# A change to a kernel

A Trainium2 kernel in Tile for eight cores. Each change is traced through the code before it is run; then its result is given, and at the end why.

## The inputs

From the reference program:

~~~python
D_MODEL = 1024
BATCH = 1
SEQ = 512
DEPTH = 1
N_BRANCH = 3
POOL_WINDOWS = (2, 4, 8, 16)
POOL_WIDTH = D_MODEL // 2
POOL_GROUP = POOL_WIDTH // len(POOL_WINDOWS)
CONV_WIDTH = D_MODEL // 2
CONV_K = 3
HEAD_DIM = 64
ATTN_GROUPS = ((128, 1), (512, 4), (2048, 16))
HEADS_PER_GROUP = 4
N_HEADS = HEADS_PER_GROUP * len(ATTN_GROUPS)
ATTN_WIDTH = N_HEADS * HEAD_DIM
ATTN_OUT = HEADS_PER_GROUP * HEAD_DIM
ATTN_BLOCK = 128
D_FF = 4 * D_MODEL
EPS = 1e-6
MASK_VALUE = -1e30
OFF_POOL = 0
OFF_CONV_B = OFF_POOL + POOL_WIDTH
OFF_CONV_C = OFF_CONV_B + CONV_WIDTH
OFF_CONV_X = OFF_CONV_C + CONV_WIDTH
OFF_Q = OFF_CONV_X + CONV_WIDTH
OFF_K = OFF_Q + ATTN_WIDTH
OFF_V = OFF_K + ATTN_WIDTH
OFF_GATE = OFF_V + ATTN_WIDTH
IN_COLS = OFF_GATE + N_BRANCH * D_MODEL
kernel_name = "hybrid_pool_conv_dilated_attn_block"
_drawn_inputs = setup_float32
def setup_float32(seed: int = 0) -> dict:
    key = jax.random.key(0)
    ks = jax.random.split(key, 17)
    L, D = DEPTH, D_MODEL
    def nrm(k, shape, fan_in):
        return jax.random.normal(k, shape, jnp.float32) * (fan_in ** -0.5)
    def gain(k, shape):
        return 1.0 + 0.02 * jax.random.normal(k, shape, jnp.float32)
    return {
        "x": jax.random.normal(ks[0], (BATCH, SEQ, D), jnp.float32),
        "norm_mix": gain(ks[1], (L, D)),
        "w_in": nrm(ks[2], (L, D, IN_COLS), D),
        "b_gate": 0.01 * jax.random.normal(ks[3], (L, N_BRANCH * D), jnp.float32),
        "pool_mix": nrm(ks[4], (L, len(POOL_WINDOWS), POOL_GROUP, POOL_GROUP), POOL_GROUP),
        "pool_scale": gain(ks[5], (L, POOL_WIDTH)),
        "conv_w": nrm(ks[6], (L, CONV_K, CONV_WIDTH), CONV_K),
        "q_gain": gain(ks[7], (L, HEAD_DIM)),
        "k_gain": gain(ks[8], (L, HEAD_DIM)),
        "w_pool_up": nrm(ks[9], (L, POOL_WIDTH, D), POOL_WIDTH),
        "w_conv_out": nrm(ks[10], (L, CONV_WIDTH, D), CONV_WIDTH),
        "w_attn_up": nrm(ks[11], (L, ATTN_OUT, D), ATTN_OUT),
        "w_o": nrm(ks[12], (L, D, D), D),
        "norm_mlp": gain(ks[13], (L, D)),
        "w_ff1": nrm(ks[14], (L, D, D_FF), D),
        "w_ff2": nrm(ks[15], (L, D_FF, D), D_FF),
    }
def setup_float32(seed=0):
    import zlib
    import numpy as np
    out = dict(_drawn_inputs(seed))
    spreads = {}
    factors = {'norm_mix': 2.752,
     'b_gate': 21.853,
     'pool_scale': 28.255,
     'q_gain': 30.061,
     'k_gain': 30.652,
     'norm_mlp': 12.317}
    for name, (base, spread) in spreads.items():
        noise = np.random.default_rng([zlib.crc32(name.encode()), seed]).standard_normal(out[name].shape)
        drawn = base * np.exp(spread * noise) if base else spread * noise
        out[name] = __import__('jax').numpy.asarray(drawn.astype(out[name].dtype))
    for name, factor in factors.items():
        out[name] = (out[name] * factor).astype(out[name].dtype)
    return out
def setup_inputs():
    return {k: jnp.asarray(v).astype(jnp.bfloat16) for k, v in setup_float32(0).items()}
~~~

## The kernel

This version passes the check below. Lines that stand in the diff are not repeated here, as marked.

~~~python
import ml_dtypes
import numpy as np
import concourse.bass as bass
from concourse import mybir
BF = mybir.dt.bfloat16
F32 = mybir.dt.float32
ALU = mybir.AluOpType
AF = mybir.ActivationFunctionType
AX = mybir.AxisListType
ET = mybir.EngineType
GROUPS = [list(range(8))]
ALL = ("core_a", "core_b", "hbm")
NEG = -1e30
EPS = 1e-6
def input_shard_spec():
    return {
        "conv_w": (None, None, ALL),
        "w_pool_up": (None, None, ALL),
        "w_conv_out": (None, None, ALL),
        "w_attn_up": (None, None, ALL),
        "w_o": (None, None, ALL),
        "w_ff1": (None, None, ALL),
        "w_ff2": (None, ALL, None),
    }
def _constants():
    bf = ml_dtypes.bfloat16
    ident = np.eye(128, dtype=np.float32)
    l = np.arange(128)
    dl = l[:, None] - l[None, :]
    def m0(drho):
        rel = 4 * dl + drho
        return np.where((rel >= 0) & (rel <= 128), 0.0, NEG)
    own = np.stack([np.stack([m0(r - rk) for rk in range(2)], 1) for r in range(2)], 1)
    oth = np.stack(
        [np.stack([np.stack([m0(2 * p - 2 * (1 - p) + r - rk) for rk in range(2)], 1) for r in range(2)], 1) for p in range(2)], 0
    )
    m1 = np.where(dl >= 0, 0.0, NEG)
    m2 = np.where((dl >= 0) & (dl % 4 == 0), 0.0, NEG)
    stat = np.concatenate([2 * ident, m1, m2, own.reshape(128, 512)], 1)
    band = np.zeros((4, 128, 288), np.float32)
    for g in range(4):
        w = 2 ** (g + 1)
        s = np.arange(128)[:, None]
        t = np.arange(144)[None, :]
        inw = (t - s >= 0) & (t - s < w)
        first = inw / np.minimum(t + 1, w)
        rest = inw / w
        d = (t == s) * 1.0
        band[g, :, :144] = first - d
        band[g, :, 144:] = rest - d
    sel = np.zeros((128, 16), np.float32)
    sel[np.arange(128), np.arange(128) % 16] = 1.0
    return ident.astype(bf), stat.astype(bf), oth.reshape(2, 128, 512).astype(bf), band.astype(bf), sel.astype(bf)
def kernel(tc, ins, outs):
    nc = tc.nc
    out = outs[0]
    c_id, c_stat, c_oth, c_band, c_sel = (nc.inline_tensor(a, name=f"const{i}") for i, a in enumerate(_constants()))
    with (
        tc.sbuf_pool(name="w", bufs=1) as wp,
        tc.sbuf_pool(name="work", bufs=2) as sp,
        tc.psum_pool(name="mm", bufs=4) as pm,
        tc.psum_pool(name="tp", bufs=2) as pt,
        tc.psum_pool(name="sc", bufs=1) as ps,
    ):
        manual = tc.manual_schedule(engines={ET.PE, ET.Activation, ET.DVE, ET.Pool, ET.SP})
        manual.__enter__()
# ... lines 67 to 73 stand in the diff
        nc.vector.memset(epst[:], EPS)
        scr = wp.tile([128, 1], F32, name="scr")
        nc.scalar.activation(scr[:], epst[:], AF.Sqrt)
        xr = ins["x"][0].rearrange("(l rho) d -> rho l d", rho=4)
        x_t = {}
        for r in range(2):
            for p in range(2):
                x_t[r, p] = wp.tile([128, 1024], BF, name=f"x{r}{p}")
                nc.sync.dma_start(out=x_t[r, p][:], in_=xr[2 * p + r])
        pid = nc.sync.partition_id()
        wiq = ins["w_in"][0].rearrange("(a p) n -> p a n", p=128)
        j = pid // 2
        par = pid % 2
        wq = wp.tile([128, 8, 9, 64], BF, name="wq")
        wcb = wp.tile([128, 8, 2, 64], BF, name="wcb")
        wxp = wp.tile([128, 8, 2, 64], BF, name="wxp")
        def head(base, g, slot):
# ... lines 91 to 97 stand in the diff
        nc.sync.dma_start(out=stat[:], in_=c_stat[:, :])
        ident2 = stat[:, 0:128]
        oth = wp.tile([128, 512], BF, name="oth")
        nc.sync.dma_start(out=oth[:], in_=c_oth[bass.ds(par, 1)].rearrange("o p f -> (o p) f"))
        nc.sync.dma_start(out=wxp[:, :, 0, :], in_=wiq[:, :, bass.ds(1536 + pid * 64, 64)])
        nc.sync.dma_start(out=wxp[:, :, 1, :], in_=wiq[:, :, bass.ds(pid * 64, 64)])
        nc.sync.dma_start(out=wcb[:, :, 0, :], in_=wiq[:, :, bass.ds(1024 + pid * 64, 64)])
        nc.sync.dma_start(out=wcb[:, :, 1, :], in_=wiq[:, :, bass.ds(512 + pid * 64, 64)])
        for base, g, slot in ((3584, 0, 6), (3584, 1, 7), (3584, 2, 8)):
            head(base, g, slot)
        band = wp.tile([128, 288], BF, name="band")
        nc.sync.dma_start(out=band[:], in_=c_band[bass.ds(j, 1)].rearrange("o p f -> (o p) f"))
        wg = wp.tile([128, 3, 8, 128], BF, name="wg")
        for e in range(3):
            nc.sync.dma_start(out=wg[:, e], in_=wiq[:, :, bass.ds(4352 + e * 1024 + pid * 128, 128)])
        mix = wp.tile([128, 4, 128], BF, name="mix")
        nc.sync.dma_start(out=mix[:], in_=ins["pool_mix"][0].rearrange("g c d -> c g d"))
        pup = wp.tile([128, 4, 128], BF, name="pup")
        nc.sync.dma_start(out=pup[:], in_=ins["w_pool_up"][0].rearrange("(g p) n -> p g n", p=128))
        wpc = wp.tile([128, 8, 128], BF, name="wpc")
        nc.sync.dma_start(out=wpc[64:128], in_=ins["w_conv_out"][0].rearrange("(a p) n -> p a n", p=64))
        wat = wp.tile([64, 4, 128], BF, name="wat")
        nc.sync.dma_start(out=wat[:], in_=ins["w_attn_up"][0].rearrange("(a p) n -> p a n", p=64))
        wo = wp.tile([128, 8, 128], BF, name="wo")
        nc.sync.dma_start(out=wo[:], in_=ins["w_o"][0].rearrange("(a p) n -> p a n", p=128))
        vec = wp.tile([32, 128], BF, name="vec")
        nc.gpsimd.memset(vec[:], 0.0)
        pid_g = nc.gpsimd.partition_id()
        for h in range(2):
            nc.gpsimd.dma_start(out=vec[26:27, 64 * h : 64 * h + 64], in_=ins["q_gain"][:, :])
            nc.gpsimd.dma_start(out=vec[27:28, 64 * h : 64 * h + 64], in_=ins["k_gain"][:, :])
        nc.gpsimd.dma_start(out=vec[16:20, :], in_=ins["pool_scale"][0].rearrange("(a p) -> a p", p=128))
        nc.gpsimd.dma_start(out=vec[23:26, 0:64], in_=ins["conv_w"][0])
        nmlp = ins["norm_mlp"][0].rearrange("(a p) -> a p", p=128)
        nc.gpsimd.dma_start(out=vec[8:9, :], in_=nmlp[bass.ds(pid_g, 1), :])
        bg = ins["b_gate"][0].rearrange("(e n) -> e n", e=3)
        nc.gpsimd.dma_start(out=vec[20:23, :], in_=bg[:, bass.ds(pid_g * 128, 128)])
        pid_v = nc.vector.partition_id()
        par_v = pid_v % 2
        pid_t = nc.tensor.partition_id()
        par_t = pid_t % 2
        ones = wp.tile([128, 1], BF, name="ones")
        nc.vector.memset(ones[:], 1.0)
        onesf = wp.tile([128, 128], F32, name="onesf")
        nc.vector.memset(onesf[:], 1.0)
        ue = wp.tile([64, 6, 128], BF, name="ue")
        nc.vector.memset(ue[:, 0:2, 0:1], 0.0)
        w1 = [wp.tile([128, 8, 256], BF, name=f"w1{h}") for h in range(2)]
        w1s = ins["w_ff1"][0].rearrange("(a p) n -> p a n", p=128)
        w2 = wp.tile([128, 4, 1024], BF, name="w2")
        w2s = ins["w_ff2"][0].rearrange("(a p) n -> p a n", p=128)
        sel = wp.tile([128, 16], BF, name="sel")
        def late(dst, src, mark):
            nc.gpsimd.memset(mark, 0.0)
            nc.sync.dma_start(out=dst, in_=src)
        pcs = [wp.tile([128, 256], BF, name=f"pcs{r}") for r in range(2)]
        pca = [wp.tile([128, 8, 256], BF, name=f"pca{r}") for r in range(2)]
        ys = [wp.tile([64, 128], BF, name=f"ys{r}") for r in range(2)]
        ya = [wp.tile([64, 8, 128], BF, name=f"ya{r}") for r in range(2)]
        ms = [wp.tile([128, 256], BF, name=f"ms{r}") for r in range(2)]
        ma = [wp.tile([128, 8, 256], BF, name=f"ma{r}") for r in range(2)]
        x1s = [wp.tile([128, 256], BF, name=f"x1s{r}") for r in range(2)]
        x1g = [wp.tile([128, 256], BF, name=f"x1g{r}") for r in range(2)]
# ... lines 161 to 172 stand in the diff
                n = cc.remote_dma_broadcast_einops(dst, src, remote_sem=s, **kw)
                cc.wait_inc(s, n, acquire=[dst])
# ... lines 175 to 181 stand in the diff
            gmix = wp.tile([128, 8], F32, name="gmix")
            nc.vector.tensor_copy(gmix[:], vnp[:])
            hT = [wp.tile([128, 8, 2, 128], BF, name=f"hT{r}") for r in range(2)]
            ss4 = wp.tile([128, 2, 2], F32, name="ss4")
            for r in range(2):
                for p in range(2):
# ... lines 188 to 197 stand in the diff
            nc.scalar.activation(rt4[:], ms4[:], AF.Sqrt)
# ... lines 199 to 267 stand in the diff
                        mm(
                            t[:, 256 * i : 256 * i + 256], lhsT=w(k), rhs=hT[r][:, k].rearrange("p a b -> p (a b)"),
                            start=k == 0 and i == 0, stop=k == 7 and i == len(rs) - 1, skip_group_check=True,
                        )
            def nat(ap):
                return ap.rearrange("c (l p r) -> c r p l", p=2, r=2)
            def tok(ap):
                return ap.rearrange("c (r p l) -> c r p l", p=2, r=2)
            def flat(ap):
# ... lines 277 to 303 stand in the diff
                mm(s[:, 0:256], lhsT=ident[:], rhs=stat[:, 384 + 256 * r : 640 + 256 * r], start=True, stop=False, skip_group_check=True)
                mm(s[:, 256:512], lhsT=ident[:], rhs=oth[:, 256 * r : 256 * r + 256], start=False, stop=False, skip_group_check=True)
# ... lines 306 to 314 stand in the diff
                den[r] = sp.tile([128, 1], F32, name="den")
                nc.scalar.activation(pr[r][:], s[:, 0:768], AF.Exp, bias=nm[:], accum_out=den[r][:])
            pn = {}
            def scale(r):
                rd = sp.tile([128, 1], F32, name="rd")
                nc.vector.reciprocal(rd[:], den[r][:])
                pn[r] = sp.tile([128, 768], BF, name="pn")
                nc.vector.tensor_scalar(pn[r][:], pr[r][:], rd[:], None, ALU.mult)
            def turn(r):
                tpp = pt.tile([128, 6, 128], BF, name="tpp", tag="tp")
                for i in range(6):
                    nc.tensor.transpose(tpp[:, i, :], pn[r][:, 128 * i : 128 * i + 128], ident[:])
                pT[r] = sp.tile([128, 6, 128], BF, name="pT")
                nc.vector.tensor_copy(pT[r][:], tpp[:])
            def weigh(r):
                yp = pm.tile([64, 128], F32, name="yp", tag="mm")
                vs = [v0[:, 0, 0], v0[:, 0, 1], v0[:, 1, 0], v0[:, 1, 1], v12[:, r, 0], v12[:, r, 1]]
                for i in range(6):
                    mm(yp[:], lhsT=vs[i], rhs=pT[r][:, i, :], start=i == 0, stop=i == 5)
                nc.scalar.copy(ys[r][:], yp[:])
# ... lines 335 to 341 stand in the diff
            xs = wp.tile([64, 512], BF, name="xs")
            nc.vector.tensor_tensor(xs[:], zxp[0:64], rxb[0:64], ALU.mult)
            zcb = pm.tile([128, 512], F32, name="z", tag="mm")
            zmm(zcb, wc, (0, 1), range(0, 3))
            scale(0)
            masks(1)
            scores(1)
            turn(0)
            zmm(zcb, wc, (0, 1), range(3, 8))
            cbn = wp.tile([128, 512], BF, name="cbn")
            nc.vector.tensor_tensor(cbn[:], zcb[:], rxb[:], ALU.mult)
            scale(1)
            for r in range(2):
                b = pm.tile([128, 3, 64], F32, name="qv", tag="mm")
                for k in range(8):
                    mm(b[:], lhsT=own(r, k, 0), rhs=wq[:, k, 6:9, :], start=k == 0, stop=k == 7)
                nc.scalar.activation(v12[:, r], b[:, 1:3], AF.Copy, scale=rxo[:, r : r + 1])
                nc.scalar.activation(v0[:, 0, r], b[:, 0], AF.Copy, scale=rxo[:, r : r + 1])
            tu = pt.tile([128, 4, 64], BF, name="tu", tag="tp")
            for i in range(4):
                nc.tensor.transpose(tu[:, i, :], up[:, 128 * i : 128 * i + 128], ident[0:64, 0:64])
            ut = wp.tile([128, 4, 64], BF, name="ut")
            nc.scalar.copy(ut[:], tu[:])
            o = pm.tile([128, 2, 64], F32, name="qvo", tag="mm")
            for r in range(2):
                for k in range(8):
                    mm(o[:, r], lhsT=own(r, k, 1), rhs=wq[:, k, 6, :], start=k == 0 and r == 0, stop=k == 7 and r == 1, skip_group_check=True)
            for r in range(2):
                nc.scalar.activation(v0[:, 1, r], o[:, r], AF.Copy, scale=rxo[:, 2 + r : 3 + r])
            nc.vector.tensor_tensor(
                ue[:, 2:6].rearrange("c (p r) l -> c r p l", r=2), tok(cbn[0:64]), tok(xs[:]), ALU.mult
            )
            nc.vector.tensor_copy(ue[:, 0:2, 1:128], ue[:, 4:6, 0:127])
            turn(1)
            bgh = wp.tile([128, 3], F32, name="bgh")
            nc.vector.tensor_scalar(bgh[:], vt[:, 20:23], 0.5, None, ALU.mult)
            ghalf = wp.tile([128, 1], F32, name="ghalf")
            nc.vector.tensor_scalar(ghalf[:], vt[:, 8:9], 0.5, None, ALU.mult)
            weigh(0)
            pd = pm.tile([64, 512], F32, name="pd", tag="mm")
            for i in range(4):
                n = 144 if i < 3 else 128
                bo = 0 if i == 0 else 144
                mm(
                    pd[:, 128 * i : 128 * i + n], lhsT=ut[:, i, :], rhs=band[:, bo : bo + n],
                    start=i == 0, stop=i == 3, skip_group_check=True,
                )
            weigh(1)
            for r in range(2):
                nc.scalar.copy(pcs[r][0:64].rearrange("c (p l) -> c p l", p=2), nat(pd[:])[:, r])
            cv = wp.tile([64, 3, 4, 128], BF, name="cv")
            for i in range(3):
                nc.vector.tensor_scalar(cv[:, i], ue[:, i : i + 4], vt[0:64, 23 + i : 24 + i], None, ALU.mult)
            nc.vector.tensor_tensor(cv[:, 1], cv[:, 1], cv[:, 0], ALU.add)
            nc.vector.tensor_tensor(cv[:, 2], cv[:, 2], cv[:, 1], ALU.add)
            for r in range(2):
                nc.vector.tensor_tensor(
                    pcs[r][64:128].rearrange("c (p l) -> c p l", p=2), cv[:, 2].rearrange("c (p r) l -> c r p l", r=2)[:, r],
                    tok(cbn[64:128])[:, r], ALU.mult,
                )
                send(pca[r][:], pcs[r][:], **AG)
            tg = {}
            def gate(r, e):
                c = slice(256 * r, 256 * r + 256)
                z = pm.tile([128, 256], F32, name="zg", tag="mm")
                zmm(z, lambda k: wg[:, e, k], (r,), range(8))
                zn = sp.tile([128, 256], F32, name="zn")
                nc.vector.tensor_tensor(zn[:], z[:], rxb[:, c], ALU.mult)
                tg[r, e] = sp.tile([128, 256], BF, name=f"tg{e}")
                nc.scalar.activation(tg[r, e][:], zn[:], AF.Tanh, bias=bgh[:, e : e + 1], scale=0.5)
            def branches(r):
                zp = pm.tile([128, 256], F32, name="zp", tag="mm")
                zc = pm.tile([128, 256], F32, name="zc", tag="mm")
                for R in range(8):
                    mm(zp[:], lhsT=wpc[0:64, R, :], rhs=pca[r][0:64, R, :], start=R == 0, stop=R == 7)
                    mm(zc[:], lhsT=wpc[64:128, R, :], rhs=pca[r][64:128, R, :], start=R == 0, stop=R == 7)
                mp = sp.tile([128, 256], BF, name="mp")
                mc = sp.tile([128, 256], BF, name="mc")
                mpc = sp.tile([128, 256], BF, name="mpc")
                nc.vector.scalar_tensor_tensor(mp[:], tg[r, 0][:], 1.0, zp[:], ALU.add, ALU.mult)
                nc.vector.scalar_tensor_tensor(mc[:], tg[r, 1][:], 1.0, zc[:], ALU.add, ALU.mult)
                nc.vector.tensor_tensor(mpc[:], mp[:], mc[:], ALU.add)
                za = pm.tile([128, 256], F32, name="za", tag="mm")
                for i in range(4):
                    mm(za[:], lhsT=wat[:, i, :], rhs=ya[r][:, 2 * i : 2 * i + 2, :], start=i == 0, stop=i == 3)
                mat = sp.tile([128, 256], BF, name="mat")
# ... lines 428 to 434 stand in the diff
                for p in range(2):
                    mm(
                        zo[:, 128 * p : 128 * p + 128], lhsT=x_t[r, p][:, bass.ds(pid_t * 128, 128)], rhs=ident2,
                        start=p == 0, stop=False, skip_group_check=True,
                    )
            def outproj(r):
                zo = zo_t[r]
                for R in range(8):
                    mm(zo[:], lhsT=wo[:, R, :], rhs=ma[r][:, R, :], start=False, stop=R == 7, skip_group_check=True)
                nc.scalar.activation(x1g[r][:], zo[:], AF.Copy, scale=ghalf[:])
                send(x1a[r][:], x1g[r][:], **AG)
                nc.vector.tensor_scalar(x1s[r][:], zo[:], 0.5, None, ALU.mult)
            sqx = wp.tile([128, 512], BF, name="sqx")
            def squares(r):
                nc.vector.tensor_tensor(sqx[:, 256 * r : 256 * r + 256], x1s[r][:], x1s[r][:], ALU.mult)
            def owncols(r):
# ... lines 451 to 457 stand in the diff
            for g in range(4):
                nc.tensor.transpose(tm[:, g, :], mix[:, g, :], ident[:])
            mT = wp.tile([128, 4, 128], BF, name="mT")
            nc.scalar.copy(mT[:], tm[:])
            pus = wp.tile([128, 4, 128], BF, name="pus")
            nc.vector.tensor_tensor(pus[:], pup[:], vt[:, 16:20].unsqueeze(2).to_broadcast([128, 4, 128]), ALU.mult)
            gate(1, 0)
            for h in range(2):
                wps = pm.tile([64, 4, 128], F32, name="wps", tag="mm")
                for i in range(4):
                    R = 4 * h + i
                    mm(
                        wps[:, i, :], lhsT=mT[:, R // 2, 64 * (R % 2) : 64 * (R % 2) + 64], rhs=pus[:, R // 2, :], start=i == 0, stop=i == 3, skip_group_check=True
                    )
                nc.scalar.copy(wpc[0:64, 4 * h : 4 * h + 4], wps[:])
            branches(0)
            late(w1[0][:], w1s[:, :, 0:256], w1[0][0:1, 0, 0:1])
            gate(1, 1)
            gate(1, 2)
            residual(0)
            branches(1)
            outproj(0)
            late(w1[1][:], w1s[:, :, 256:512], w1[1][0:1, 0, 0:1])
            squares(0)
            residual(1)
            owncols(0)
            outproj(1)
            for h in range(2):
                late(w2[:, 2 * h : 2 * h + 2], w2s[:, 2 * h : 2 * h + 2], w2[0:1, 2 * h, 0:1])
            nc.sync.dma_start(out=sel[:], in_=c_sel[:, :])
            squares(1)
            hid = [wp.tile([128, 4, 256], BF, name=f"hid{r}") for r in range(2)]
            r2 = wp.tile([128, 4], F32, name="r2")
            def ff1(r, ms_):
                for m in ms_:
                    f = pm.tile([128, 256], F32, name="f", tag="mm")
                    for R in range(8):
                        mm(f[:], lhsT=w1[m // 2][:, R, 128 * (m % 2) : 128 * (m % 2) + 128], rhs=x1a[r][:, R, :], start=R == 0, stop=R == 7)
                    rl = sp.tile([128, 256], BF, name="rl")
                    nc.scalar.activation(rl[:], f[:], AF.Relu)
                    nc.vector.tensor_tensor(hid[r][:, m], rl[:], rl[:], ALU.mult)
            def rowsums():
                pss = pt.tile([128, 4], F32, name="pss", tag="tp")
                for t in range(4):
                    mm(pss[:, t : t + 1], lhsT=sqx[:, 128 * t : 128 * t + 128], rhs=ones[:], start=t == 0, stop=t == 3, skip_group_check=True)
                nc.vector.tensor_copy(sss[:], pss[:])
                send(ssa[:], sss[:], **AG)
            def rowscale():
                ssr = wp.tile([128, 4], F32, name="ssr")
# ... lines 507 to 553 stand in the diff
~~~

## The check

Each version is built for the chip and then run in the instruction-level simulator with its race detector on. The run must end, and the outputs must be finite and agree with the reference within bounds. A version can fail by a data race, a semaphore race, a deadlock, NaN or inf, wrong values, a read of memory that it has not written, or a refusal by the build. The simulator fills memory that was never written with NaN and refuses most reads of bytes that still belong to an earlier tile. Tile gives a tile its slot at its first write; tiles of one tag take their slots in the order in which the code first writes them, while other ready work may be reordered; a deadlock over slots is found when the kernel is built.

## Change 1, to the kernel above

~~~diff
--- before.py
+++ after.py
@@ -67,7 +67,7 @@
         ident = wp.tile([128, 128], BF, name="ident")
         nc.scalar.dma_start(out=ident[:], in_=c_id[:, :])
         vnm = wp.tile([8, 128], BF, name="vnm")
-        nc.scalar.dma_start(out=vnm[:], in_=ins["norm_mix"][0].rearrange("(a p) -> a p", p=128))
+        nc.gpsimd.dma_start(out=vnm[:], in_=ins["norm_mix"][0].rearrange("(a p) -> a p", p=128))
         warm = wp.tile([128, 512], BF, name="warm")
         nc.vector.memset(warm[:], 0.0)
         epst = wp.tile([128, 1], F32, name="epst")
@@ -91,7 +91,7 @@
             off = base + g * 256 + j * 64
             nc.sync.dma_start(out=wq[:, :, slot, :], in_=wiq[:, :, bass.ds(off, 64)])
         for base, g, slot in (
-            (2816, 0, 0), (2816, 1, 1), (2048, 0, 2), (2048, 1, 3), (2048, 2, 4), (2816, 2, 5),
+            (2816, 0, 0), (2816, 1, 1), (2816, 2, 2), (2048, 0, 3), (2048, 1, 4), (2048, 2, 5),
         ):
             head(base, g, slot)
         stat = wp.tile([128, 896], BF, name="stat")
@@ -161,12 +161,15 @@
         x1a = [wp.tile([128, 8, 256], BF, name=f"x1a{r}") for r in range(2)]
         sss = wp.tile([128, 4], F32, name="sss")
         ssa = wp.tile([128, 8, 4], F32, name="ssa")
-        part = [wp.tile([128, 1024], BF, name=f"part{t}") for t in range(4)]
-        rsi = [wp.tile([128, 1024], BF, name=f"rsi{t}") for t in range(4)]
-        fin = [wp.tile([16, 1024], BF, name=f"fin{t}") for t in range(4)]
-        fo = [wp.tile([128, 1024], BF, name=f"fo{t}") for t in range(4)]
-        shared = [*pca, *ya, *ma, *x1a, ssa, *rsi, *fo]
-        with tc.collective(replica_groups=GROUPS, shared_outs=[t[:] for t in shared], sems=17) as cc:
+        part = [[wp.tile([128, 512], BF, name=f"part{t}{h}") for h in range(2)] for t in range(4)]
+        rsi = [[wp.tile([128, 512], BF, name=f"rsi{t}{h}") for h in range(2)] for t in range(4)]
+        fin = [[wp.tile([16, 512], BF, name=f"fin{t}{h}") for h in range(2)] for t in range(4)]
+        fo = [[wp.tile([128, 512], BF, name=f"fo{t}{h}") for h in range(2)] for t in range(4)]
+        xpad = [wp.tile([128, 1024], BF, name=f"xpad{t}") for t in range(4)]
+        for t in range(4):
+            nc.gpsimd.memset(xpad[t][:], 0.0)
+        shared = [*pca, *ya, *ma, *x1a, ssa, *sum(rsi, []), *sum(fo, [])]
+        with tc.collective(replica_groups=GROUPS, shared_outs=[t[:] for t in shared], sems=25) as cc:
             sems = iter(cc.sems)
             def send(dst, src, **kw):
                 s = next(sems)
@@ -175,7 +178,7 @@
             AG = dict(repeat="R p f -> S p R f")
             mm = nc.tensor.matmul
             wps0 = pm.tile([128, 512], F32, name="wps0", tag="mm")
-            for i in range(5):
+            for i in range(3):
                 mm(wps0[:], lhsT=warm[:, 0:128], rhs=warm[:], start=True, stop=True, skip_group_check=True)
             vnp = pt.tile([128, 8], BF, name="vnp", tag="tp")
             nc.tensor.transpose(vnp[:], vnm[:], ident[0:8, 0:8])
@@ -188,10 +191,16 @@
                     x = x_t[r, p]
                     sq = sp.tile([128, 1024], BF, name="sq")
                     nc.scalar.activation(sq[:], x[:], AF.Square, accum_out=ss4[:, p, r : r + 1])
+            for r in range(2):
+                n = 8 if r == 0 else 6
+                for p in range(2):
+                    x = x_t[r, p]
                     tp = pt.tile([128, 8, 128], BF, name="tp", tag="tp")
                     for k in range(8):
                         nc.tensor.transpose(tp[:, k, :], x[:, 128 * k : 128 * k + 128], ident[:])
-                    nc.vector.tensor_tensor(hT[r][:, :, p, :], tp[:], gmix[:].unsqueeze(2).to_broadcast([128, 8, 128]), ALU.mult)
+                    nc.vector.tensor_tensor(hT[r][:, 0:n, p, :], tp[:, 0:n], gmix[:, 0:n].unsqueeze(2).to_broadcast([128, n, 128]), ALU.mult)
+                    for k in range(n, 8):
+                        nc.scalar.activation(hT[r][:, k, p, :], tp[:, k], AF.Copy, scale=gmix[:, k : k + 1])
             ms4 = wp.tile([128, 4], F32, name="ms4")
             nc.vector.tensor_scalar(ms4[:], ss4[:].rearrange("p a b -> p (a b)"), 1.0 / 1024, EPS, ALU.mult, ALU.add)
             rt4 = wp.tile([128, 4], F32, name="rt4")
@@ -199,69 +208,80 @@
             ebo = wp.tile([128, 4], F32, name="ebo")
             rxo = wp.tile([128, 4], F32, name="rxo")
             rx4 = wp.tile([128, 4], F32, name="rx4")
+            rxh = wp.tile([128, 2, 4], BF, name="rxh")
             for q in range(2):
                 off = (par_v if q == 0 else 1 - par_v) * 2
                 nc.vector.tensor_scalar(ebo[:, 2 * q : 2 * q + 2], ms4[:, bass.ds(off, 2)], EPS, None, ALU.mult)
             nc.vector.reciprocal(rx4[:], rt4[:])
-            for q in range(2):
-                off = (par_v if q == 0 else 1 - par_v) * 2
-                nc.vector.tensor_copy(rxo[:, 2 * q : 2 * q + 2], rx4[:, bass.ds(off, 2)])
-            eb8 = wp.tile([128, 8], F32, name="eb8")
-            for r in range(2):
-                nc.vector.tensor_copy(eb8[:, 3 * r : 3 * r + 3], ebo[:, r : r + 1].to_broadcast([128, 3]))
-            nc.vector.tensor_copy(eb8[:, 6:8], ebo[:, 2:4])
-            dg = []
-            for r in range(2):
-                for p in range(2):
-                    d = wp.tile([128, 128], F32, name=f"dg{r}{p}")
-                    nc.gpsimd.tensor_scalar(d[:], ident[:], rx4[:, 2 * p + r : 2 * p + r + 1], 1.0, ALU.mult, ALU.mult)
-                    dg.append(d)
             def own(r, k, q):
                 flat = hT[r][:].rearrange("p a b f -> p (a b f)")
                 off = par_t * 128 + k * 256 if q == 0 else (1 - par_t) * 128 + k * 256
                 return flat[:, bass.ds(off, 128)]
             v0 = wp.tile([128, 2, 2, 64], BF, name="v0")
             v12 = wp.tile([128, 2, 2, 64], BF, name="v12")
-            k0T = wp.tile([64, 2, 2, 128], BF, name="k0T")
-            kT = [wp.tile([128, 2, 128], BF, name=f"kT{r}") for r in range(2)]
-            qT = [wp.tile([128, 2, 128], BF, name=f"qT{r}") for r in range(2)]
             def rms(dst, src, n, bias):
                 sq = sp.tile([128, n, 64], F32, name=f"qsq{n}")
                 nc.scalar.activation(sq[:], src, AF.Square)
                 ss = sp.tile([128, n], F32, name=f"qss{n}")
                 nc.vector.tensor_reduce(ss[:], sq[:], AX.X, ALU.add)
-                nc.vector.scalar_tensor_tensor(ss[:], ss[:], 1.0 / 64, bias, ALU.mult, ALU.add)
-                nc.scalar.activation(ss[:], ss[:], AF.Sqrt)
+                for lo, hi, b in bias:
+                    nc.scalar.activation(ss[:, lo:hi], ss[:, lo:hi], AF.Sqrt, bias=ebo[:, b : b + 1], scale=1.0 / 64)
                 rn = sp.tile([128, n], F32, name=f"qrn{n}")
                 nc.vector.reciprocal(rn[:], ss[:])
                 nc.vector.tensor_tensor(dst, src, rn[:].unsqueeze(2).to_broadcast([128, n, 64]), ALU.mult)
-            qa = pm.tile([128, 8, 64], F32, name="qa", tag="mm")
-            na = wp.tile([128, 8, 64], BF, name="na")
-            nb = [wp.tile([128, 3, 64], BF, name=f"nb{r}") for r in range(2)]
-            for r in range(2):
+            nk = [wp.tile([128, 3, 64], BF, name=f"nk{r}") for r in range(2)]
+            nq = [wp.tile([128, 3, 64], BF, name=f"nq{r}") for r in range(2)]
+            no = wp.tile([128, 2, 64], BF, name="no")
+            for r in range(2):
+                qk = pm.tile([128, 3, 64], F32, name="qk", tag="mm")
                 for k in range(8):
-                    mm(qa[:, 3 * r : 3 * r + 3], lhsT=own(r, k, 0), rhs=wq[:, k, 0:3, :], start=k == 0 and r == 0, stop=k == 7, skip_group_check=True)
+                    mm(qk[:], lhsT=own(r, k, 0), rhs=wq[:, k, 0:3, :], start=k == 0, stop=k == 7)
+                rms(nk[r][:], qk[:], 3, [(0, 3, r)])
+            qo = pm.tile([128, 2, 64], F32, name="qo", tag="mm")
             for r in range(2):
                 for k in range(8):
-                    mm(qa[:, 6 + r], lhsT=own(r, k, 1), rhs=wq[:, k, 0, :], start=False, stop=k == 7, skip_group_check=True)
-            rms(na[:], qa[:], 8, eb8[:])
+                    mm(qo[:, r], lhsT=own(r, k, 1), rhs=wq[:, k, 0, :], start=k == 0 and r == 0, stop=k == 7, skip_group_check=True)
             vps = pt.tile([128, 32], BF, name="vps", tag="tp")
             nc.tensor.transpose(vps[:], vec[:], ident[0:32, 0:32])
             vt = wp.tile([128, 32], F32, name="vt")
             nc.vector.tensor_copy(vt[:], vps[:])
+            rms(no[:], qo[:], 2, [(0, 1, 2), (1, 2, 3)])
             gain = wp.tile([128, 1], F32, name="gain")
             nc.vector.scalar_tensor_tensor(gain[:], vt[:, 26:27], 0.125, vt[:, 27:28], ALU.mult, ALU.mult)
-            rxb = wp.tile([128, 512], F32, name="rxb")
-            rxp = pt.tile([128, 512], F32, name="rxp", tag="tp")
-            for i in range(4):
-                mm(rxp[:, 128 * i : 128 * i + 128], lhsT=onesf[:], rhs=dg[i][:], start=i == 0, stop=i == 3, skip_group_check=True)
-            nc.scalar.copy(rxb[:], rxp[:])
+            kall = wp.tile([128, 6, 128], BF, name="kall")
+            qall = [wp.tile([128, 2, 128], BF, name=f"qall{r}") for r in range(2)]
+            qq = []
             for r in range(2):
                 qb = pm.tile([128, 3, 64], F32, name="qb", tag="mm")
                 for k in range(8):
                     mm(qb[:], lhsT=own(r, k, 0), rhs=wq[:, k, 3:6, :], start=k == 0, stop=k == 7)
-                rms(nb[r][:], qb[:], 3, eb8[:, 3 * r : 3 * r + 3])
+                qq.append(qb)
+            rms(nq[0][:], qq[0][:], 3, [(0, 3, 0)])
+            tk = pt.tile([128, 6, 128], BF, name="tk", tag="tp")
+            for r in range(2):
+                nc.tensor.transpose(tk[:, r], nk[r][:, 0:2].rearrange("p a b -> p (a b)"), ident[:])
+                nc.tensor.transpose(tk[0:64, 4 + r], nk[r][:, 2], ident[:])
+            for r in range(2):
+                nc.tensor.transpose(tk[0:64, 2 + r], no[:, r], ident[:])
+            nc.vector.tensor_scalar(kall[:, 0:2], tk[:, 0:2], gain[:], None, ALU.mult)
+            nc.vector.tensor_scalar(kall[0:64, 2:6], tk[0:64, 2:6], gain[0:64], None, ALU.mult)
+            rms(nq[1][:], qq[1][:], 3, [(0, 3, 1)])
             nc.scalar.activation(scr[:], epst[:], AF.Exp)
+            nc.vector.tensor_copy(rxh[:, 0], rx4[:])
+            nc.vector.tensor_tensor(rxh[:, 1], rx4[:], rxh[:, 0], ALU.subtract)
+            for q in range(2):
+                off = (par_v if q == 0 else 1 - par_v) * 2
+                nc.vector.tensor_copy(rxo[:, 2 * q : 2 * q + 2], rx4[:, bass.ds(off, 2)])
+            rxb = wp.tile([128, 512], F32, name="rxb")
+            rxp = pm.tile([128, 512], F32, name="rxp", tag="mm")
+            def rowscales():
+                for r in range(2):
+                    for p in range(2):
+                        c = 256 * r + 128 * p
+                        for h in range(2):
+                            mm(rxp[:, c : c + 128], lhsT=rxh[:, h, 2 * p + r : 2 * p + r + 1].to_broadcast([128, 128]), rhs=ident[:],
+                               start=r + p + h == 0, stop=r + p + h == 3, skip_group_check=True)
+                nc.scalar.copy(rxb[:], rxp[:])
             def zmm(t, w, rs, ks):
                 for k in ks:
                     for i, r in enumerate(rs):
@@ -277,27 +297,17 @@
                 return ap.rearrange("p a b -> p (a b)")
             wx = lambda k: flat(wxp[:, k])
             wc = lambda k: flat(wcb[:, k])
+            def turnq(r):
+                tq = pt.tile([128, 2, 128], BF, name="tq", tag="tp")
+                nc.tensor.transpose(tq[:, 0], flat(nq[r][:, 0:2]), ident[:])
+                nc.tensor.transpose(tq[0:64, 1], nq[r][:, 2], ident[:])
+                nc.vector.tensor_copy(qall[r][:, 0], tq[:, 0])
+                nc.vector.tensor_copy(qall[r][0:64, 1], tq[0:64, 1])
             zxp = pm.tile([128, 512], F32, name="z", tag="mm")
             zmm(zxp, wx, (0, 1), range(0, 2))
-            to = pt.tile([64, 2, 128], BF, name="to", tag="tp")
-            for r in range(2):
-                nc.tensor.transpose(to[:, r], na[:, 6 + r], ident[:])
-            nc.vector.tensor_scalar(k0T[:, 1], to[:], gain[0:64], None, ALU.mult)
-            for r in range(2):
-                tk = pt.tile([128, 4, 128], BF, name="tk", tag="tp")
-                nc.tensor.transpose(tk[:, 0, :], flat(na[:, 3 * r : 3 * r + 2]), ident[:])
-                nc.tensor.transpose(tk[0:64, 1, :], na[:, 3 * r + 2], ident[:])
-                nc.vector.tensor_scalar(k0T[:, 0, r], tk[0:64, 0, :], gain[0:64], None, ALU.mult)
-                nc.scalar.copy(qT[r][0:64, 0], tk[0:64, 1, :])
-                nc.vector.tensor_scalar(kT[r][64:128, 0], tk[64:128, 0, :], gain[64:128], None, ALU.mult)
-            zmm(zxp, wx, (0, 1), range(2, 5))
-            for r in range(2):
-                tq = pt.tile([128, 2, 128], BF, name="tq", tag="tp")
-                nc.tensor.transpose(tq[:, 0, :], flat(nb[r][:, 0:2]), ident[:])
-                nc.tensor.transpose(tq[:, 1, :], flat(nb[r][:, 1:3]), ident[:])
-                nc.scalar.copy(qT[r][64:128, 1], tq[64:128, 0, :])
-                nc.vector.tensor_scalar(kT[r][64:128, 1], tq[64:128, 1, :], gain[64:128], None, ALU.mult)
-                nc.vector.tensor_copy(qT[r][64:128, 0], tq[0:64, 0, :])
+            turnq(0)
+            zmm(zxp, wx, (0, 1), range(2, 4))
+            turnq(1)
             s_t, pr, den, pT = {}, {}, {}, {}
             def masks(r):
                 s = s_t[r] = ps.tile([128, 1024], F32, name="s")
@@ -306,9 +316,9 @@
                 mm(s[:, 512:768], lhsT=ident[:], rhs=stat[:, 128:384], start=True, stop=False, skip_group_check=True)
             def scores(r):
                 s = s_t[r]
-                mm(s[:, 0:512], lhsT=qT[r][0:64, 0, :], rhs=k0T[:].rearrange("p a b c -> p (a b c)"), start=False, stop=True, skip_group_check=True)
-                mm(s[:, 512:640], lhsT=qT[r][64:128, 0, :], rhs=kT[r][64:128, 0, :], start=False, stop=False, skip_group_check=True)
-                mm(s[:, 640:768], lhsT=qT[r][64:128, 1, :], rhs=kT[r][64:128, 1, :], start=False, stop=True, skip_group_check=True)
+                mm(s[:, 0:512], lhsT=qall[r][0:64, 0, :], rhs=flat(kall[0:64, 0:4]), start=False, stop=True, skip_group_check=True)
+                mm(s[:, 512:640], lhsT=qall[r][64:128, 0, :], rhs=kall[64:128, r, :], start=False, stop=False, skip_group_check=True)
+                mm(s[:, 640:768], lhsT=qall[r][0:64, 1, :], rhs=kall[0:64, 4 + r, :], start=False, stop=True, skip_group_check=True)
                 nm = sp.tile([128, 1], F32, name="nm")
                 nc.vector.tensor_reduce(nm[:], s[:, 0:768], AX.X, ALU.max, negate=True)
                 pr[r] = sp.tile([128, 768], BF, name="pr")
@@ -335,7 +345,8 @@
                 send(ya[r][:], ys[r][:], **AG)
             masks(0)
             scores(0)
-            zmm(zxp, wx, (0, 1), range(5, 8))
+            zmm(zxp, wx, (0, 1), range(4, 8))
+            rowscales()
             up = wp.tile([64, 512], BF, name="up")
             for r in range(2):
                 nc.vector.tensor_tensor(nat(up[:])[:, r], tok(zxp[64:128])[:, r], tok(rxb[64:128])[:, r], ALU.mult)
@@ -428,7 +439,6 @@
                 nc.vector.scalar_tensor_tensor(mat[:], tg[r, 2][:], 1.0, za[:], ALU.add, ALU.mult)
                 nc.vector.tensor_tensor(ms[r][:], mat[:], mpc[:], ALU.add)
                 send(ma[r][:], ms[r][:], **AG)
-            x1k = wp.tile([128, 4, 128], BF, name="x1k")
             zo_t = {}
             def residual(r):
                 zo = zo_t[r] = pm.tile([128, 256], F32, name="zo", tag="mm")
@@ -451,7 +461,8 @@
                 tx = pt.tile([128, 2, 128], BF, name="tx", tag="tp")
                 for p in range(2):
                     nc.tensor.transpose(tx[:, p, :], x1s[r][:, 128 * p : 128 * p + 128], ident[:])
-                nc.vector.tensor_copy(x1k[:, 2 * r : 2 * r + 2], tx[:])
+                for p in range(2):
+                    nc.vector.tensor_copy(xpad[2 * r + p][:, bass.ds(pid_v * 128, 128)], tx[:, p])
             for e in range(3):
                 gate(0, e)
             tm = pt.tile([128, 4, 128], BF, name="tm", tag="tp")
@@ -507,47 +518,37 @@
                 nc.vector.tensor_reduce(ssr[:], ssa[:].rearrange("p a b -> p b a"), AX.X, ALU.add)
                 nc.vector.tensor_scalar(ssr[:], ssr[:], 1.0 / 1024, EPS, ALU.mult, ALU.add)
                 nc.vector.reciprocal(r2[:], ssr[:])
-            def ff2(t):
+            def ff2(t, h):
                 r, p = t // 2, t % 2
-                for h in range(2):
-                    f2 = pm.tile([128, 512], F32, name="f2", tag="mm")
-                    for m in range(4):
-                        mm(f2[:], lhsT=hid[r][:, m, 128 * p : 128 * p + 128], rhs=w2[:, m, 512 * h : 512 * h + 512], start=m == 0, stop=m == 3)
-                    if h == 0:
-                        nc.scalar.activation(part[t][:, 0:512], f2[:], AF.Copy, scale=r2[:, t : t + 1])
-                    else:
-                        nc.vector.tensor_scalar(part[t][:, 512:1024], f2[:], r2[:, t : t + 1], None, ALU.mult)
-                mycol = part[t][:, bass.ds(pid_v * 128, 128)]
-                nc.vector.tensor_tensor(mycol, mycol, x1k[:, t], ALU.add)
-                send(rsi[t][:], part[t][:], rearrange="R (S a) f -> S (R a) f")
-            def last(t):
-                fin_ps = ps.tile([16, 1024], F32, name="s")
-                for h in range(2):
-                    mm(fin_ps[:, 512 * h : 512 * h + 512], lhsT=sel[:], rhs=rsi[t][:, 512 * h : 512 * h + 512], start=True, stop=True)
-                nc.scalar.copy(fin[t][:, 0:512], fin_ps[:, 0:512])
-                nc.vector.tensor_copy(fin[t][:, 512:1024], fin_ps[:, 512:1024])
-                send(fo[t][:], fin[t][:], repeat="R a f -> S (R a) f")
-            def store(t):
+                f2 = pm.tile([128, 512], F32, name="f2", tag="mm")
+                for m in range(4):
+                    mm(f2[:], lhsT=hid[r][:, m, 128 * p : 128 * p + 128], rhs=w2[:, m, 512 * h : 512 * h + 512], start=m == 0, stop=m == 3)
+                nc.vector.scalar_tensor_tensor(part[t][h][:], f2[:], r2[:, t : t + 1], xpad[t][:, 512 * h : 512 * h + 512], ALU.mult, ALU.add)
+                send(rsi[t][h][:], part[t][h][:], rearrange="R (S a) f -> S (R a) f")
+            def last(t, h):
+                fin_ps = pt.tile([16, 512], F32, name="fin_ps", tag="tp")
+                mm(fin_ps[:], lhsT=sel[:], rhs=rsi[t][h][:], start=True, stop=True)
+                nc.scalar.copy(fin[t][h][:], fin_ps[:])
+                send(fo[t][h][:], fin[t][h][:], repeat="R a f -> S (R a) f")
+            def store(t, h):
                 r, p = t // 2, t % 2
                 orow = out[0].rearrange("(l rho) d -> rho l d", rho=4)[2 * p + r]
-                nc.sync.dma_start(out=orow, in_=fo[t][:])
+                nc.sync.dma_start(out=orow[:, 512 * h : 512 * h + 512], in_=fo[t][h][:])
             ff1(0, range(0, 2))
             rowsums()
             owncols(1)
             ff1(0, range(2, 4))
             ff1(1, range(0, 2))
             rowscale()
-            ff2(0)
+            ff2(0, 0)
+            ff2(0, 1)
             ff1(1, range(2, 4))
-            ff2(1)
-            last(0)
-            ff2(2)
-            last(1)
-            store(0)
-            ff2(3)
-            last(2)
-            store(1)
-            last(3)
-            store(2)
-            store(3)
+            todo = [(t, h) for t in range(4) for h in range(2)]
+            for i, (t, h) in enumerate(todo):
+                if i + 2 < len(todo):
+                    ff2(*todo[i + 2])
+                last(t, h)
+                if i:
+                    store(*todo[i - 1])
+            store(*todo[-1])
         manual.__exit__(None, None, None)
~~~

### Trace

1. The diff in order.
 - `vnm` load moves from the scalar queue to gpsimd.
 - `wq` slots are reordered: `(2816,2,2)`, `(2048,0,3)`, `(2048,1,4)`, `(2048,2,5)`.
 - `part`, `rsi`, `fin`, `fo` are split into halves of 512 columns; `xpad` (4 × [128,1024]) is new, with a Pool memset; `sems=17` becomes 25.
 - Warm matmuls fall from 5 to 3; the `hT` build for r=1 is shared between DVE and ACT.
 - `dg`, `eb8`, `na`, `nb`, `k0T`, `kT`, `qT` go; `nk`, `nq`, `no`, `kall`, `qall`, `rxh` come. `qa` becomes `qk`/`qo` (tag "mm"); `rxp` moves from tag "tp" to "mm".
 - The `to`/`tk`/`tq` block becomes one `tk` and `turnq(r)`.
 - `scores` takes operands from other partitions, into PSUM tile `s`.
 - `rowscales()` is called after `zxp` is complete.
 - `x1k` is replaced by `xpad`; `ff2`, `last`, `store` work per half; `fin_ps` moves from pool "sc" to tag "tp".

2. Slots of `wq`. OFF_Q = 2048, OFF_K = 2816, OFF_V = 3584. Slots 0..2 are now k0, k1, k2, slots 3..5 are q0, q1, q2, slots 6..8 are v. `qk` uses `wq[:, k, 0:3, :]`, `qb` uses 3:6, `qo` uses slot 0 (k0 of the other parity). The readers of v keep 6:9. The mapping agrees with its readers.

3. Semaphores. The gathers for `pca`, `ya`, `ma`, `x1a` take 2 each and `ssa` takes 1: 9. The old tail took 4 + 4, giving 17. The new tail takes 8 `rsi` and 8 `fo`: 9 + 16 = 25, equal to `sems=25`. Each send has its own semaphore through `next(sems)`, so two sends in flight do not fill one count.

4. `hT` for r=1: n = 6. DVE reads `tp[:, 0:6]`, ACT reads `tp[:, 6]` and `tp[:, 7]`, all in one bank. Can the two engines collide there? Tile serializes a same-bank pair of two different engines within a tensor, so no. `hT` chunks 0..5 and 6..7 together cover all 8 before `own` reads them.

5. `rms`. `ss` holds the sum of squares; Sqrt with `scale=1/64` and `bias=ebo` gives sqrt(ss/64 + ebo). Before, `scalar_tensor_tensor` formed the same sum ahead of the Sqrt. Bias indices: `(0,3,r)` for own, `(0,1,2)` and `(1,2,3)` for `no`, matching `ebo` 0:2 own and 2:4 other. `ebo` is written before the first call. Same value.

6. `kall`. For r = 0, `tk[:, 0]` gets k0 on partitions 0–63 and k1 on 64–127; `tk[0:64, 4]` gets k2; `tk[0:64, 2]` the other parity's k0. The reads are `tk[:, 0:2]` and `tk[0:64, 2:6]`, and every byte of both was transposed first. `gain` is computed before. `kall[0:64, 0:4]` is own r0, own r1, other r0, other r1, the order of the masks in `stat` and `oth`. `turnq` gives q0 on 0–63 and q1 on 64–127 of `qall[r][:, 0]`, and q2 on 0–63 of `qall[r][:, 1]`. The unwritten upper half of `qall[r][:, 1]` and of `kall[:, 2:6]` is never read, since `scores` slices `0:64` there. The values are right.

7. `rowscales`. `rxh[:, 0]` is the bf16 rounding of `rx4`, `rxh[:, 1]` the remainder. A broadcast stationary column times `ident` yields `rx4[l]` on every output row. Start holds only at r=p=h=0, clearing the bank's bits; later columns meet clear bits and overwrite, and h=1 adds onto h=0. Stop holds at 1+1+1 = 3. Sound, and `rxb` is written before `up` and `xs` read it.

8. "mm" has 4 slots. PE order of first writes: wps0, qk, qk, qo, qb, qb, zxp, rxp, zcb. `qb` for r=1 is the fifth live candidate after `wps0`; `qk` for r=0 was drained by `rms(nk[0])` earlier in order. `rxp` is first written in `rowscales()`, after `zxp`, with both `qb` drained by `rms(nq[...])` earlier. Is there a cycle? `zxp` waits for `rxb`, `rxb` waits for `rxp`, and `rxp` needs only a slot freed by earlier readers. No cycle. In "tp" the tiles `tk`, `tq`, `tq` are each evacuated by DVE copies placed before the next need.

9. `scores`. The tile is `ps.tile([128, 1024], F32)`: 4 KiB, two banks. Columns 0:512 are the first bank, 512:1024 the second. The old calls:
 - `s[:, 0:512]` with `qT[r][0:64, 0, :]`: rows 0–63, first bank.
 - `s[:, 512:640]` with `qT[r][64:128, 0, :]`: rows 64–127, second bank.
 - `s[:, 640:768]` with `qT[r][64:128, 1, :]`: rows 64–127, second bank.

 So each bank took K=64 writes from one row tile only, and the removed lines paid for that: the transpose of `nb[r][:, 1:3]` and the copy `qT[r][64:128, 0], tq[0:64, 0, :]` put the operands on 64–127.

10. The new calls, r = 0:
 - `s[:, 0:512]`, `lhsT=qall[r][0:64, 0, :]`: row tile 0, first bank.
 - `s[:, 512:640]`, `lhsT=qall[r][64:128, 0, :]`, `rhs=kall[64:128, r, :]`: row tile 64, second bank.
 - `s[:, 640:768]`, `lhsT=qall[r][0:64, 1, :]`, `rhs=kall[0:64, 4 + r, :]`: row tile 0, second bank.

 The last two are neighbours on PE, both with K=64 and M=128, from disjoint row tiles, into one bank and all four quadrants. Does queue order keep them apart? The Trainium skill's PSUM page states that different row tiles may not access one bank at the same time, that software must synchronize them, and that such pairs were measured to raise the collision error, at 4 or more fp32 columns. Each writes 128 columns.

11. Does anything else separate them? The columns 512:640 and 640:768 are disjoint, so there is no data dependency between them, and the rule is by bank, not address. Tile gives two TensorE instructions only queue order, which is not enough across row tiles. The TensorE page says matmuls start and complete in program order, yet also that matmuls in distinct row groups run concurrently with starts about 4 ns apart, so in-order completion does not forbid overlap. Nothing on PE stands between the two calls. The pair is unordered in one bank, for r = 0 and again for r = 1.

12. Other K=64 matmuls. In `branches`, rows 0–63 write `zp` and rows 64–127 write `zc`, separate tiles and so separate banks. `tu` and `za` use rows 0–63 only. `masks` uses K=128. The transposes in `tk` and `tq` read all 128 rows; their 64-partition outputs are column extents. Only `scores` mixes row tiles in one bank.

13. The tail. `xpad[t]` is zeroed by Pool, then `owncols` writes 128 columns at `pid_v * 128`, then `ff2` reads halves; Tile tracks these. The residual is added once across cores, as with `mycol`. `todo` has 8 entries: ff2 for 0 and 1 come first; i=0 issues ff2(1,0), last(0,0); a middle trip i=4 issues ff2(3,0), last(2,0), store(1,1); i=7 issues last(3,1), store(3,0); then store(3,1). All 8 are stored. `fin_ps` [16,512] fp32 fills exactly one bank. SBUF grows by `xpad`'s 8 KiB, with several tiles removed; the exact total cannot be formed with lines left out.

14. Forecast. Arithmetic, layout, semaphore count and slots hold. The one fault is steps 10 and 11: adjacent matmuls from row tiles 64 and 0 into the second bank of `s`, with nothing ordering them. It is met at `scores(0)`, before any output exists, and should be reported as a PSUM bank conflict.

Verdict before the run: it fails with a data race (chance of passing: 9 in 100).

### Result

The version failed with a data race.

~~~text
concourse.bass_interp.WorkerRaceCondition: Worker process crashed during simulation: 1 (exit code 1), 2 (exit code 1), 3 (exit code 1), 4 (exit code 1), 5 (exit code 1), 6 (exit code 1), 7 (exit code 1), 8 (exit code 1)
Worker 1 raised bass_rust.PsumBankConflict: PSUM bank conflict (core 0): PE WRITE(s_475) and the earlier PE WRITE(s_475) both use PSUM bank 7, partitions 0-31, and nothing orders them: the earlier instruction is PE instruction #216 and engine PE is only synchronized with PE instructions through #194. PSUM collision: two Tensor Engine matmuls from different row tiles (stationary operands at SBUF partitions 64 and 0, tiling mode 64x128) write the same PSUM bank quadrant (partitions 0-127 and 0-127) without ordering. The PE array runs different row tiles of one tiling mode concurrently; on trn2 t [cut]
Prior Instruction I-480 :  PE Matmult out=[dt.float32@s_475_set+512:[[1024, 128], [1, 128]]] in=[dt.bfloat16@kall_403_set+49152:[[768, 64], [1, 128]], dt.bfloat16@qall0_404_set+16384:[[256, 64], [1, 128]]] start_tensor_calc=False stop_tensor_calc=False tile_size=(64, 128) tile_position=(64, 0) ldweights=False  layer=timed_kernel
Current Instruction I-481 :  PE Matmult out=[dt.float32@s_475_set+640:[[1024, 128], [1, 128]]] in=[dt.bfloat16@kall_403_set+512:[[768, 64], [1, 128]], dt.bfloat16@qall0_404_set+128:[[256, 64], [1, 128]]] start_tensor_calc=False stop_tensor_calc=True tile_size=(64, 128) tile_position=(0, 0) ldweights=False  update:S[PE_88]+=6 layer=timed_kernel
Prior Instruction Traceback:
File "kernel.py", line 347, in kernel
scores(0)
File "kernel.py", line 320, in scores
mm(s[:, 512:640], lhsT=qall[r][64:128, 0, :], rhs=kall[64:128, r, :], start=False, stop=False, skip_group_check=True)
~~~

## Trying a fix

Steps 10 and 11 found this fault: I-480 is the `s[:, 512:640]` matmul at tile_position (64, 0), I-481 the `s[:, 640:768]` one at (0, 0), both in bank 7. The message is cut. Group 2's operands must return to partitions 64-127, leaving one row tile.

~~~diff
--- before.py
+++ after.py
@@ -261,9 +261,10 @@
             for r in range(2):
                 nc.tensor.transpose(tk[:, r], nk[r][:, 0:2].rearrange("p a b -> p (a b)"), ident[:])
-                nc.tensor.transpose(tk[0:64, 4 + r], nk[r][:, 2], ident[:])
+                nc.tensor.transpose(tk[:, 4 + r], nk[r][:, 1:3].rearrange("p a b -> p (a b)"), ident[:])
             for r in range(2):
                 nc.tensor.transpose(tk[0:64, 2 + r], no[:, r], ident[:])
             nc.vector.tensor_scalar(kall[:, 0:2], tk[:, 0:2], gain[:], None, ALU.mult)
-            nc.vector.tensor_scalar(kall[0:64, 2:6], tk[0:64, 2:6], gain[0:64], None, ALU.mult)
+            nc.vector.tensor_scalar(kall[0:64, 2:4], tk[0:64, 2:4], gain[0:64], None, ALU.mult)
+            nc.vector.tensor_scalar(kall[64:128, 4:6], tk[64:128, 4:6], gain[64:128], None, ALU.mult)
             rms(nq[1][:], qq[1][:], 3, [(0, 3, 1)])
             nc.scalar.activation(scr[:], epst[:], AF.Exp)
@@ -301,7 +302,7 @@
                 tq = pt.tile([128, 2, 128], BF, name="tq", tag="tp")
                 nc.tensor.transpose(tq[:, 0], flat(nq[r][:, 0:2]), ident[:])
-                nc.tensor.transpose(tq[0:64, 1], nq[r][:, 2], ident[:])
+                nc.tensor.transpose(tq[:, 1], flat(nq[r][:, 1:3]), ident[:])
                 nc.vector.tensor_copy(qall[r][:, 0], tq[:, 0])
-                nc.vector.tensor_copy(qall[r][0:64, 1], tq[0:64, 1])
+                nc.vector.tensor_copy(qall[r][64:128, 1], tq[64:128, 1])
             zxp = pm.tile([128, 512], F32, name="z", tag="mm")
             zmm(zxp, wx, (0, 1), range(0, 2))
@@ -319,5 +320,5 @@
                 mm(s[:, 0:512], lhsT=qall[r][0:64, 0, :], rhs=flat(kall[0:64, 0:4]), start=False, stop=True, skip_group_check=True)
                 mm(s[:, 512:640], lhsT=qall[r][64:128, 0, :], rhs=kall[64:128, r, :], start=False, stop=False, skip_group_check=True)
-                mm(s[:, 640:768], lhsT=qall[r][0:64, 1, :], rhs=kall[0:64, 4 + r, :], start=False, stop=True, skip_group_check=True)
+                mm(s[:, 640:768], lhsT=qall[r][64:128, 1, :], rhs=kall[64:128, 4 + r, :], start=False, stop=True, skip_group_check=True)
                 nm = sp.tile([128, 1], F32, name="nm")
                 nc.vector.tensor_reduce(nm[:], s[:, 0:768], AX.X, ALU.max, negate=True)
~~~

Transposing heads 1:3 together puts k2 and q2 on partitions 64-127, so both K=64 writes to the second bank come from row tile 64, while the first bank keeps row tile 0. Every half that is copied is written, and `gain` holds values on all 128 partitions. No tile, slot or semaphore is added. The remaining risk is a second fault in the new `rowscales` or in the halved tail, which this early stop would have hidden; both traced cleanly. Chance of passing: 88 in 100.

The patched version passed the check.

The run confirms that this patch passes the whole simulated program, tail included; it was not run on a chip. It cures the fault and adds no wait. Given up are group 2's place on partitions 0–63 and the single `tensor_scalar` over `kall[0:64, 2:6]`. The cause's "must return to partitions 64-127" is too strong: moving group 1's operands to 0–63 would also leave one row tile. No other printed place needs mending.

## Why change 1 failed

The rule that decides is on the Trainium skill's PSUM page: different row tiles may not access one bank at once, and software must order them, since queue order does not.

The old kernel needed no such order, because q1, k1, q2 and k2 all lay on partitions 64–127.

A chip would be harmed: the page records error 1004 for such writes at 4 or more fp32 columns.

The trace in hindsight. The forecast was right, by the true cause; steps 10 and 11 decided it. Step 9 is incomplete: "each bank took K=64 writes from one row tile only" holds, but the two lines it names, the transpose of `nb[r][:, 1:3]` and the copy into `qT[r][64:128, 0]`, placed only k2 and q1; q2 came from `flat(nb[r][:, 0:2])` through `tq[64:128, 0, :]`, and k1 through `tk[64:128, 0, :]`. The count of 25 semaphores recomputes. Step 13 is false in saying that the SBUF total "cannot be formed with lines left out": every marked gap in the listing stands in the diff, so it could have been formed. The failing run stopped in `scores(0)`, before the new tail. The patched version's pass, with the tail outside its diff, settles the tail for the simulator.

To carry over. When the operands of a matmul that uses only some of the array's rows (K of 64 or less) move to other partitions, list every matmul that writes the same PSUM bank and compare the start partitions of their stationary operands. Two of them from different row tiles of one tiling mode that write a common quadrant of the bank, neighbours on PE or not, must not be left to queue order: move their operands to one row tile, give them separate banks, or add an ordering beyond queue order.
